# A change to a kernel

A Trainium2 kernel in raw Bass. Each change is traced through the code before it is run; then its result is given, and at the end why.

## The inputs

From the reference program:

~~~python
D_MODEL = 1024
BATCH = 1
SEQ = 256
DEPTH = 2
DEC_BATCH = 8
DEC_SEQ = 8
PAST_LEN = 2048
PAGE_SIZE = 128
D_MIX = D_MODEL
D_SSD = D_MIX // 2
SSD_HEAD_DIM = 64
N_SSD_HEADS = D_SSD // SSD_HEAD_DIM
N_SSD_GROUPS = 2
SSD_HEADS_PER_GROUP = N_SSD_HEADS // N_SSD_GROUPS
D_STATE = 128
CONV_W = 4
CONV_DIM = D_SSD + 2 * N_SSD_GROUPS * D_STATE
D_ATTN = D_MIX - D_SSD
HEAD_DIM = 64
N_Q_HEADS = D_ATTN // HEAD_DIM
N_KV_HEADS = 2
Q_PER_KV = N_Q_HEADS // N_KV_HEADS
KV_DIM = N_KV_HEADS * HEAD_DIM
WINDOW = 128
BLOCK = 128
ROPE_THETA = 10000.0
N_META = 16
META_PAD = (-N_META) % BLOCK
IN_DIM = D_SSD + CONV_DIM + N_SSD_HEADS + D_ATTN + 2 * KV_DIM
D_FF = 2816
N_EXPERTS = 8
TOP_K = 2
MOE_BLOCK = 128
N_DENSE = (DEPTH + 1) // 2
N_MOE = DEPTH // 2
EPS = 1e-6
NEG = -1e30
ATTN_SCALE = HEAD_DIM ** -0.5
kernel_name = 'hymba_ssd_swa_sink_moe_step'
~~~

The reference program's inputs, by name, type and shape:

~~~text
x_prompt: float32 [1, 256, 1024]
x_sample: float32 [8, 8, 1024]
state_ssm: float32 [2, 8, 8, 64, 128]
state_conv: float32 [2, 8, 3, 1024]
cache_meta_k: float32 [2, 8, 16, 2, 64]
cache_meta_v: float32 [2, 8, 16, 2, 64]
cache_win_k: float32 [2, 8, 128, 2, 64]
cache_win_v: float32 [2, 8, 128, 2, 64]
meta_tokens: float32 [16, 1024]
norm_mix_w: float32 [2, 1024]
w_in: float32 [2, 1024, 2312]
conv_w: float32 [2, 4, 1024]
conv_b: float32 [2, 1024]
dt_bias: float32 [2, 8]
a_log: float32 [2, 8]
d_skip: float32 [2, 8]
ssd_norm_w: float32 [2, 512]
q_norm_w: float32 [2, 64]
k_norm_w: float32 [2, 64]
sinks: float32 [2, 8]
attn_norm_w: float32 [2, 512]
w_out: float32 [2, 1024, 1024]
norm_ffn_w: float32 [2, 1024]
w_gate: float32 [1, 1024, 2816]
w_up: float32 [1, 1024, 2816]
w_down: float32 [1, 2816, 1024]
w_router: float32 [1, 1024, 8]
moe_w_gate: float32 [1, 8, 1024, 2816]
moe_w_up: float32 [1, 8, 1024, 2816]
moe_w_down: float32 [1, 8, 2816, 1024]
~~~

## The kernel

This version passes the check below. Parts that the changes do not touch are left out, as marked.

~~~python
from contextlib import ExitStack
import numpy as np
import concourse.bass as bass
from concourse import mybir
F32 = mybir.dt.float32
U32 = mybir.dt.uint32
I32 = mybir.dt.int32
ALU = mybir.AluOpType
ACT = mybir.ActivationFunctionType
AX = mybir.AxisListType
D = 1024
DK = D // 128
LAYERS = 2
META, SEQ = 16, 256
NP = META + SEQ
SB, ST = 8, 8
NT = NP + SB * ST
TILES = ((0, 128), (128, 128), (256, NT - 256))
HEADS, STATE, CONV_W = 8, 128, 4
NPAD = NP + 3 + SB * (ST + 3)
RAWC = NP + (SB + 1) * (ST + 3)
NCONV = NPAD - 3
S0 = NP + 3
WIN = 128
FF = 2816
FC = FF // 128
EXPERTS = 8
SLOTS = 112
ROUTED = NT - META
PASSES = 3
ROWS_OF_RANK = (108, 112, 100, 96, 90, 86, 82, 78)
RANK_AT = (0, 7, 1, 6, 2, 5, 4, 3)
ROWS_AT = tuple(ROWS_OF_RANK[r] for r in RANK_AT)
FIRST_KEY = 4096.0
EPS = 1e-6
NEG = -1e30
# ... lines 37 to 42 stand in the diff
IN_SLABS, OUT_SLABS = 10, 4
FOLDED = (0, 6, 3, 6)
SAMPLE_COLS = ((0, 80, 208), (192, 0, 128))
UPPER = ((0, NT), (128, NT), (256, NT))
UOFF = (0, NT, NT + NT - 128)
UCOLS = NT + (NT - 128) + (NT - 256)
PAIRS = ((0, NP), (128, NP - 128), (256, NT - 256))
POFF = (0, NP, 2 * NP - 128)
PCOLS = 2 * NP - 128 + NT - 256
LOWER = (128, 256, NT)
LOFF = (0, 128, 384)
LCOLS = 128 + 256 + NT
PARAM_ROWS = 64
R_MIX, R_FFN, R_CW, R_CB, R_SSD, R_ATT = 0, 8, 16, 48, 56, 60
def constants():
    t = np.arange(NT)
    seq = np.where(t < NP, 0, 1 + (t - NP) // ST)
    same = seq[:, None] == seq[None, :]
    upper = (same & (t[:, None] <= t[None, :])).astype(np.float32)
    lower = (same & (t[:, None] > t[None, :])).astype(np.float32)
    def rows(a):
        return np.pad(a, ((0, 128 - a.shape[0]), (0, 0)))
    parts = {"ident": np.eye(128, dtype=np.float32)}
    parts["upper"] = np.concatenate([rows(upper[a:a + n, UPPER[i][0]:]) for i, (a, n) in enumerate(TILES)], 1)
    parts["lower"] = np.concatenate([rows(lower[a:a + n, :LOWER[i]]) for i, (a, n) in enumerate(TILES)], 1)
    parts["halves"] = np.kron(np.eye(2), np.ones((64, 64))).astype(np.float32)
    turn = np.zeros((128, 128), np.float32)
    for m in range(128):
        if m % 64 < 32:
            turn[m + 32, m] = -1.0
        else:
            turn[m - 32, m] = 1.0
    parts["turn"] = turn
    pos = np.where(t < NP, t, PAST + (t - NP) % ST).astype(np.float32)
    inv = np.float32(10000.0) ** (-np.arange(32, dtype=np.float32) / np.float32(32))
    ang = (pos[None, :] * inv[np.arange(128) % 32][:, None]).astype(np.float32).astype(np.float64)
    parts["cos"] = np.cos(ang).astype(np.float32)
    parts["sin"] = np.sin(ang).astype(np.float32)
    def mask(ok):
        return rows(np.where(ok, 0.0, NEG).astype(np.float32))
    def prompt(i0, ni, nj):
        i, j = np.arange(i0, i0 + ni)[:, None], np.arange(nj)[None, :]
        return mask((j <= i) & ((j < META) | (i - j < WIN)))
    parts["mask0"] = prompt(0, 128, 128)
    parts["mask1"] = prompt(128, 128, 256)
# ... lines 88 to 97 left out
    parts["expert"] = (np.arange(128)[:, None] % 32 == np.arange(EXPERTS)[None, :]).astype(np.float32)
# ... lines 99 to 116 left out
GROUP = 4
# ... lines 118 to 123 left out
def weight_loads(a, l):
    whole = slice(0, 128)
# ... lines 126 to 128 left out
    rows = w.rearrange("(k p) n -> p k n", p=128)
# ... lines 130 to 132 left out
    for part in range(2):
        slabs.append([(whole, lambda s: s.rearrange("p (k n) -> p k n", k=4), w[512 * part:512 * part + 512, 1544:2056].rearrange("(k p) n -> p k n", p=128))])
# ... lines 135 to 137 left out
    for i in range(2):
        slabs.append([(slice(64 * g, 64 * g + 64), lambda s: s.rearrange("p (k n) -> p k n", k=4),
# ... lines 140 to 159 left out
def hymba_step(nc, a, o):
    fixed = weight_loads(a, 0) + weight_loads(a, 1)
    seen = [0] * RING
    arrives = []
    for n, loads in enumerate(fixed):
        seen[n % RING] += 16 * len(loads)
        arrives.append(seen[n % RING])
    fixed_seen = list(seen)
    FIRST = (0, IN_SLABS + OUT_SLABS + FFN_SLABS)
    MOE0 = len(fixed)
    scope = ExitStack()
    with scope:
# ... lines 172 to 177 left out
        ring = sb("ring", RING * SLAB)
# ... lines 179 to 188 left out
        xg_rows = nc.dram_tensor("xg_rows", [(PASSES * EXPERTS + 1) * SLOTS, D], F32, kind="Internal").ap()
        y_rows = nc.dram_tensor("y_rows", [(PASSES * EXPERTS + 1) * SLOTS, D], F32, kind="Internal").ap()
        crowded = sb("crowded", 1 + EXPERTS, I32)
        order_of = sb("order_of", EXPERTS, U32)
# ... lines 193 to 202 left out
        slots = [ring[:, i * SLAB:(i + 1) * SLAB] for i in range(RING)]
# ... lines 204 to 283 left out
        yT = arena[:, 10864:10864 + DK * SLOTS]
        pick = arena[:, 10864:10864 + 3 * SLOTS].rearrange("p (i s) -> p i s", i=3)
        last_pick = arena[:, 11300:11300 + 3 * SLOTS].rearrange("p (i s) -> p i s", i=3)
        last_rows = arena[0:SLOTS, 8608:8608 + NT]
        xrows = arena[0:SLOTS, 13300:13300 + D]
        blank = arena[0:SLOTS, 10440:10440 + D]
        ysum = arena[:, 14400:14400 + 6 * D].rearrange("p (i c n) -> p i c n", i=3, c=2)
        gsil = [arena[:, 11760 + GROUP * SLOTS * i:11760 + GROUP * SLOTS * (i + 1)] for i in range(2)]
        route = arena[:, 12700:13100]
        w_row = arena[:, 14400:14400 + D]
        ranks = arena[:, 13120:13248]
        logitsT = arena[:, 13300:13300 + NT]
        rstd_t = arena[:, 13110:13113]
        def R(i, n=24, w=8):
            return route[:, i:i + n].rearrange("p (i e) -> p i e", e=w)
        sm = [0]
        def little(n):
            sm[0] += n
            assert sm[0] <= 512
            return small[:, sm[0] - n:sm[0]]
        eps = little(1)
        qkw = [little(1) for _ in range(4)]
        dskip = [little(4) for _ in range(LAYERS)]
        sinks = [little(8) for _ in range(LAYERS)]
        sink_s = [little(2) for _ in range(LAYERS)]
        dtb = [little(8) for _ in range(LAYERS)]
        alog = [little(8) for _ in range(LAYERS)]
        nega = little(8)
        dt = little(24).rearrange("p (i h) -> p i h", i=3)
        dta = little(24).rearrange("p (i h) -> p i h", i=3)
        dw = [little(24) for _ in range(5)]
        cstok = little(24).rearrange("p (i h) -> p i h", i=3)
        wdec = little(24).rearrange("p (i h) -> p i h", i=3)
        sink_c = [little(2) for _ in range(LAYERS)]
        nsink = [little(18) for _ in range(LAYERS)]
        nsink_s = [little(2) for _ in range(LAYERS)]
        nm, es, sums = little(18), little(18), little(18)
        nm_s, es_s, sums_s = little(2), little(2), little(2)
        rstd_y = little(2)
        csrow = rstd[0:8, :]
        ones = sb("ones", 128)
        slab_here = [sem(f"slab_here{i}") for i in range(RING)]
        slab_free = sem("slab_free")
        ident_here, const_here, tokens_here, params_here, small_here, sinks_here = (
            sem(x) for x in ("ident_here", "const_here", "tokens_here", "params_here", "small_here", "sinks_here"))
# ... lines 329 to 334 stand in the diff
        prev_psum, prev_ready = sem("prev_psum"), sem("prev_ready")
        proj_psum, proj_dve, proj_raw, proj_z = sem("proj_psum"), sem("proj_dve"), sem("proj_raw"), sem("proj_z")
        qksq_ready, qksum_psum, qkrstd_ready, qkn_ready, rot_psum, qk_ready = (
            sem(x) for x in ("qksq_ready", "qksum_psum", "qkrstd_ready", "qkn_ready", "rot_psum", "qk_ready"))
        conv_ready, xbc_ready, tail_psum, tail_ready = (sem(x) for x in ("conv_ready", "xbc_ready", "tail_psum", "tail_ready"))
        dt_dve, dt_act, cs_psum, cs_ready, wdec_ready = (
            sem(x) for x in ("dt_dve", "dt_act", "cs_psum", "cs_ready", "wdec_ready"))
        tok_psum, tok_ready, keys_psum, keys_ready = (sem(x) for x in ("tok_psum", "tok_ready", "keys_psum", "keys_ready"))
        tail_cols_ready, qs_ready = sem("tail_cols_ready"), sem("qs_ready")
        score_psum, negmax_ready, exp_ready, probT_psum, probT_even, probT_odd, att_psum = (
            sem(x) for x in ("score_psum", "negmax_ready", "exp_ready", "probT_psum", "probT_even", "probT_odd", "att_psum"))
        c_score_psum, c_negmax_ready, c_exp_ready, c_probT_psum, c_probT_ready, c_few_ready, c_att_psum = (
            sem(x) for x in ("c_score_psum", "c_negmax_ready", "c_exp_ready", "c_probT_psum", "c_probT_ready", "c_few_ready", "c_att_psum"))
        es_ready, ytile_ready, ysq_ready, yscaled, yturn_psum, att_mixed = (
            sem(x) for x in ("es_ready", "ytile_ready", "ysq_ready", "yscaled", "yturn_psum", "att_mixed"))
        s_KT_psum, s_KT_ready, s_score_psum, s_negmax_ready, s_exp_ready, s_prob_ready = (
            sem(x) for x in ("s_KT_psum", "s_KT_ready", "s_score_psum", "s_negmax_ready", "s_exp_ready", "s_prob_ready"))
        s_probT_psum, s_probT_dve, s_probT_act, s_att_psum = (
            sem(x) for x in ("s_probT_psum", "s_probT_dve", "s_probT_act", "s_att_psum"))
        cb_psum, cb_ready, sums_kept, decay_rows_here, decay_exp, M_ready, ypair_psum, y_ready, Bexp_ready = (
            sem(x) for x in ("cb_psum", "cb_ready", "sums_kept", "decay_rows_here", "decay_exp", "M_ready", "ypair_psum", "y_ready", "Bexp_ready"))
        h0T_psum, h0T_act, h0T_dve, xw_ready, pstate_ready, sstate_psum, sstate_ready, half_psum, half_added = (
            sem(x) for x in ("h0T_psum", "h0T_act", "h0T_dve", "xw_ready", "pstate_ready", "sstate_psum", "sstate_ready", "half_psum", "half_added"))
        mixsq_ready, mixsum_psum, mixrstd_ready, mix_ready, out_psum = (
            sem(x) for x in ("mixsq_ready", "mixsum_psum", "mixrstd_ready", "mix_ready", "out_psum"))
        gu_psum, silu_ready, hid_ready, down_psum = sem("gu_psum"), sem("silu_ready"), sem("hid_ready"), sem("down_psum")
        logit_psum, chosen, gates_exp, count_psum, placed = (sem(x) for x in ("logit_psum", "chosen", "gates_exp", "count_psum", "placed"))
        router_ready, raw_psum, raw_kept, xtok_act = (sem(x) for x in ("router_ready", "raw_psum", "raw_kept", "xtok_act"))
        xg_psum, xg_ready = sem("xg_psum"), sem("xg_ready")
        rows_blank, rows_scattered, xrows_here = (sem(x) for x in ("rows_blank", "rows_scattered", "xrows_here"))
        yT_psum, yT_ready, y_psum, ytok_ready, ytok_free, y_stored = (sem(x) for x in ("yT_psum", "yT_ready", "y_psum", "ytok_ready", "ytok_free", "y_stored"))
        y_here = [sem(f"y_here{i}") for i in range(3)]
        xtok_psum, summed, tokens_stored = (sem(x) for x in ("xtok_psum", "summed", "tokens_stored"))
        last_picked, last_psum, last_ready, last_added = (sem(x) for x in ("last_picked", "last_psum", "last_ready", "last_added"))
        dve_step, act_step = sem("dve_step"), sem("act_step")
        def sstate_bank(pr, q):
            return 3 if q and pr < 3 else 0
        block = scope.enter_context(nc.Block())
        first_pass = 0
        def slab(n):
            return slots[n % RING]
        def wait_slab(pe, n):
            pe.wait_ge(slab_here[n % RING], arrives[n])
        @block.sync
        def _(sp):
            xp, xs, mt = a["x_prompt"][0], a["x_sample"].rearrange("b t d -> (b t) d"), a["meta_tokens"]
            sp.dma_start(xtok_in[0:META, 0, :], mt).then_inc(tokens_here, 16)
            sp.dma_start(xtok_in[META:128, 0, :], xp[0:112, :]).then_inc(tokens_here, 16)
            sp.dma_start(xtok_in[:, 1, :], xp[112:240, :]).then_inc(tokens_here, 16)
            sp.dma_start(xtok_in[0:16, 2, :], xp[240:256, :]).then_inc(tokens_here, 16)
            sp.dma_start(xtok_in[16:80, 2, :], xs).then_inc(tokens_here, 16)
            for n, loads in enumerate(fixed):
                if n == 4:
                    sp.dma_start(const[:, 128:], a["const"][:, 128:]).then_inc(const_here, 16)
                if n >= RING:
                    sp.wait_ge(slab_free, n - RING + 1)
                for rows, view, src in loads:
                    sp.dma_start(view(slab(n)[rows, :]), src).then_inc(slab_here[n % RING], 16)
            def expert_rows(k, where):
# ... lines 394 to 400 stand in the diff
                    s = (MOE0 + j) % RING
                    sp.wait_ge(slab_free, k * FFN_SLABS + (MOE0 + j - RING + 1))
                    if j < GU_SLABS:
                        which, k0, nk, c0, cols = gu_slab(j)
                        w = (a["moe_w_gate"], a["moe_w_up"])[which]
                        dst = slots[s].rearrange("p (k n) -> p k n", k=nk)
                        src = w[0, e, 128 * k0:128 * (k0 + nk), c0:c0 + cols].rearrange("(k p) n -> p k n", p=128)
                    else:
                        r0 = 256 * (j - GU_SLABS)
                        dst = slots[s].rearrange("p (r n) -> p r n", r=2)
                        src = a["moe_w_down"][0, e, r0:r0 + 256, :].rearrange("(r p) n -> p r n", p=128)
                    n = dst.shape[1]
                    for i in range(PARTS):
                        if n >= PARTS:
# ... lines 415 to 428 stand in the diff
                sp.wait_ge(summed, done + 1)
                sp.dma_start(yp[0:112, :], x_tok[META:128, 0, :]).then_inc(tokens_stored, 16)
                sp.wait_ge(summed, done + 2)
                sp.dma_start(yp[112:240, :], x_tok[:, 1, :]).then_inc(tokens_stored, 16)
                sp.wait_ge(summed, done + 3)
                sp.dma_start(yp[240:256, :], x_tok[0:16, 2, :]).then_inc(tokens_stored, 16)
                sp.dma_start(ys, x_tok[16:80, 2, :]).then_inc(tokens_stored, 16)
            outputs(0)
            sp.wait_ge(tokens_stored, 16 * 4)
            with sp.If(fullest > 0):
# ... lines 439 to 445 stand in the diff
        def _(pool):
            pool.memset(ones[:, :], 1.0).then_inc(set_up, 1)
            pool.memset(small[:, :], 0.0).then_inc(set_up, 1)
            pool.wait_ge(set_up, 2)
            pool.memset(eps, EPS).then_inc(set_up, 1)
            with nc.allow_non_contiguous_dma(reason="small tables"):
                def fold_squares(n):
                    sq = squares[n]
                    for k in range(1, FOLDED[n] + 1):
                        pool.wait_ge(squares_ready, DK * n + k + 1)
                        if k > 1:
                            pool.wait_ge(squares_added, sum(FOLDED[:n]) + k - 1)
                        nc.gpsimd.tensor_tensor(sq[:, 0, :], sq[:, 0, :], sq[:, k, :], ALU.add).then_inc(squares_added, 1)
                def sample_caches(l, half):
                    bs = slice(4 * half, 4 * half + 4)
                    pool.dma_start(winK[half], a["cache_win_k"][l, bs].rearrange("b w g d -> w b (g d)")).then_inc(caches_here[half], 16)
                    pool.dma_start(winV[half], a["cache_win_v"][l, bs].rearrange("b w g d -> w b (g d)")).then_inc(caches_here[half], 16)
                def meta_caches(l):
                    pool.dma_start(metK[:, :], a["cache_meta_k"][l].rearrange("b w g d -> (b w) (g d)")).then_inc(caches_here[0], 16)
                    pool.dma_start(metV[:, :, :], a["cache_meta_v"][l].rearrange("(h b) w g d -> (b w) h (g d)", h=2)).then_inc(caches_here[0], 16)
                def load_conv_rows(l):
                    pool.dma_start(conv_rows[0:24, :], a["state_conv"][l].rearrange("b r n -> (b r) n")).then_inc(conv_rows_here, 16)
                def load_tables(l):
                    for g in range(2):
                        half = slice(64 * g, 64 * g + 64)
                        pool.dma_start(qkw[2 * l][half, :], a["k_norm_w"][l].rearrange("(d o) -> d o", o=1)).then_inc(small_here, 16)
                        pool.dma_start(qkw[2 * l + 1][half, :], a["q_norm_w"][l].rearrange("(d o) -> d o", o=1)).then_inc(small_here, 16)
                        pool.dma_start(dskip[l][half, :], a["d_skip"][l][g:8:2].partition_broadcast(64)).then_inc(small_here, 16)
                    pool.dma_start(sinks[l], a["sinks"][l].partition_broadcast(128)).then_inc(small_here, 16)
                    pool.dma_start(dtb[l], a["dt_bias"][l].partition_broadcast(128)).then_inc(small_here, 16)
                    pool.dma_start(alog[l], a["a_log"][l].partition_broadcast(128)).then_inc(small_here, 16)
                load_conv_rows(0)
                pool.wait_ge(set_up, 3)
                pool.wait_ge(xin_psum, 4)
                load_tables(0)
                pool.wait_ge(proj_psum, 1)
                for l in range(LAYERS):
                    if l:
                        pool.wait_ge(hid_ready, 1)
                        load_conv_rows(l)
                        pool.wait_ge(small_here, 16 * 9 * l)
                        load_tables(l)
                        pool.memset(blank[:, :], 0.0).then_inc(set_up, 1)
                        pool.wait_ge(set_up, 4)
                        pool.dma_start(xg_rows.rearrange("(s r) d -> s r d", s=SLOTS), bc(blank, 1, PASSES * EXPERTS + 1)).then_inc(rows_blank, 16)
                        pool.dma_start(y_rows.rearrange("(s r) d -> s r d", s=SLOTS), bc(blank, 1, PASSES * EXPERTS + 1)).then_inc(rows_blank, 16)
# ... lines 492 to 495 left out
                    for kind, src, dst in (("k", a["cache_win_k"], o["s_win_k"]), ("v", a["cache_win_v"], o["s_win_v"])):
                        pool.dma_start(dst[l, :, 0:WIN - ST].rearrange("b w g d -> b w (g d)"),
                                       src[l, :, ST:WIN].rearrange("b w g d -> b w (g d)")).then_inc(outputs_stored, 16)
# ... lines 499 to 531 left out
                    if l:
# ... lines 533 to 537 left out
                        nc.gpsimd.tensor_tensor(router[:, :, 0:EXPERTS], wdt, bc(params[:, r0:r0 + DK], 2, EXPERTS), ALU.mult).then_inc(router_ready, 1)
# ... lines 539 to 564 left out
                def rows_back(rows, paced=False):
                    for i, (t0, n) in enumerate(TILES):
                        for c in range(2):
                            if paced:
                                pool.wait_ge(gu_psum, 2 * FC + 2 * GROUPS * (EXPERTS - 1) + 7 + 2 * i + c)
# ... lines 570 to 572 left out
                for k in range(EXPERTS - 1):
                    expert_rows(k, RANK_AT[k], k)
# ... lines 575 to 577 left out
                with pool.If(fullest > 0):
                    with pool.Fori(1, PASSES) as b:
                        with pool.Fori(0, EXPERTS) as e:
                            expert_rows(b * EXPERTS + e, b * EXPERTS + e, b * EXPERTS + e - 1)
# ... lines 582 to 590 left out
        def _(pe):
            mm = nc.tensor.matmul
            owed = [0]
            def pay(ins):
                if owed[0]:
                    ins.then_inc(slab_free, 1)
                    owed[0] -= 1
                return ins
# ... lines 599 to 604 left out
            def norm_sums(n):
                first = FOLDED[n]
                if first:
                    pe.wait_ge(squares_added, sum(FOLDED[:n + 1]))
                for k in (0, *range(first + 1, DK)):
                    pe.wait_ge(squares_ready, DK * n + k + 1)
                    i = mm(bank[0][:, 0:NT], ones[:, :], squares[n][:, k, :], start=(k == 0), stop=(k == DK - 1))
                    if k < DK - 1:
                        pay(i)
                i.then_inc(sum_psum, 1)
            pe.wait_ge(ident_here, 16)
            pe.wait_ge(set_up, 3)
            pe.wait_ge(tokens_here, 80)
# ... lines 618 to 625 left out
            for l in range(LAYERS):
# ... lines 627 to 634 left out
                def column_chunk(out, w, c0):
                    for k in range(DK):
                        ins = mm(out, w[:, k, c0:c0 + 128], hnT[:, k, :], start=(k == 0), stop=(k == DK - 1))
                        if k < DK - 1:
                            pay(ins)
# ... lines 640 to 654 left out
                for c in range(4):
                    if c >= 2:
                        pe.wait_ge(proj_dve, 7 * l + (2 if c == 2 else 3))
                    for k in range(DK):
# ... lines 659 to 663 left out
                        if k < DK - 1:
                            pay(ins)
                    ins.then_inc(proj_psum, 1)
                    owed[0] += 2 * (c == 3)
                def dense(j, part):
                    if j % 2 == 0 and part == 0:
                        wait_slab(pe, s0 + 4 + j // 2)
                    if part == 0:
                        if j < 2:
                            pe.wait_ge(proj_dve, 7 * l + 6 + j)
                        elif j < 10:
# ... lines 675 to 677 left out
                    for k in range(4 * part, 4 * part + 4):
                        ins = mm(bank[1 + j % 2][:, 0:NT], sl(4 + j // 2)[:, k, 128 * (j % 2):128 * (j % 2) + 128], hnT[:, k, :], start=(k == 0), stop=(k == DK - 1))
                        if k < DK - 1:
                            pay(ins)
                    if part:
                        ins.then_inc(proj_psum, 1)
                        owed[0] += j % 2
                def head_sums(n):
                    pe.wait_ge(const_here, 16)
# ... lines 687 to 695 left out
                def running_sums():
                    pe.wait_ge(dt_dve, 3 * (l + 1))
                    for i, (t0, n) in enumerate(TILES):
                        mm(bank[6][0:8, UPPER[i][0]:NT], dta[0:n, i, :], upper[0:n, UOFF[i]:UOFF[i] + NT - t0], start=(i == 0), stop=(i == 2), skip_group_check=True)
# ... lines 700 to 717 left out
                def scores(hd):
                    c, g = hd // 2, hd % 2
                    h = slice(64 * g, 64 * g + 64)
# ... lines 721 to 736 left out
                def attend(hd):
                    c, g = hd // 2, hd % 2
                    h, cols = slice(64 * g, 64 * g + 64), slice(128 * c + 64 * g, 128 * c + 64 * g + 64)
# ... lines 740 to 746 left out
                def last_scores():
                    pe.wait_ge(keys_ready, 2 * l + 2)
                    pe.wait_ge(qk_ready, 5 * (l + 1))
                    for g in range(2):
                        h = slice(64 * g, 64 * g + 64)
# ... lines 752 to 767 left out
                def attend_last():
# ... lines 769 to 771 left out
                    for g in range(2):
                        h, out = slice(64 * g, 64 * g + 64), bank[7][:, 64 * g:64 * g + 64]
# ... lines 774 to 790 left out
                def sample_scores(half):
# ... lines 792 to 799 left out
                    for g in range(2):
                        h = slice(64 * g, 64 * g + 64)
# ... lines 802 to 825 left out
                def turn_tails(half):
# ... lines 827 to 831 left out
                    for k in range(4 * half, 4 * half + 4):
                        ins = nc.tensor.transpose(bank[7][0:27, 128 * (k % 4):128 * (k % 4) + 128], tail_cols[:, k, :], ident)
                        if k % 4 < 3:
                            pay(ins)
                    ins.then_inc(tail_psum, 1)
                def sample_attend(half):
# ... lines 838 to 840 left out
                    for g in range(2):
                        h, cols = slice(64 * g, 64 * g + 64), slice(128 * g, 128 * g + 128)
                        out = bank[0][h, 128 * half:128 * half + 128]
                        mm(out, metV[:, half, h], sprobT_met[:, cols], start=True, stop=False, skip_group_check=True)
                        mm(out, vtok[0:80, 2, h], sprobT_new[0:80, cols], start=False, stop=False, skip_group_check=True)
                        for b in range(4):
                            ins = mm(out[:, 32 * b:32 * b + 32], winV[half][:, b, h], sprobT_win[:, 128 * g + 32 * b:128 * g + 32 * b + 32],
                                     start=False, stop=(b == 3), skip_group_check=True)
# ... lines 849 to 921 left out
                def outputs_of_pair(pr):
# ... lines 923 to 926 left out
                    for hh in range(2):
                        h = 2 * pr + hh
                        pe.wait_ge(M_ready, 8 * l + h + 1)
                        for j, (j0, nj) in enumerate(TILES):
                            i0, ni = PAIRS[j]
                            mm(Y[64 * hh:64 * hh + 64, i0:i0 + ni], xdt[0:nj, j, 64 * h:64 * h + 64],
                               decay[h % 4][0:nj, POFF[j]:POFF[j] + ni], start=(j == 0), stop=False, skip_group_check=True)
                    pe.wait_ge(h0T_act, n + 1)
                    pe.wait_ge(h0T_dve, n + 1)
                    for b in range(SB):
                        for hh in range(2):
                            ins = mm(Y[64 * hh:64 * hh + 64, NP + 8 * b:NP + 8 * b + 8], h0T[pr % 2][:, b, 64 * hh:64 * hh + 64],
                                     Cgrown[pr % 2][:, hh, 8 * b:8 * b + 8], start=False, stop=(b == SB - 1), skip_group_check=True)
                    ins.then_inc(ypair_psum, 1)
                def attention_part(i, where):
# ... lines 942 to 944 left out
                    for k in range(4):
                        ins = mm(bank[where][:, 0:NT], w[:, k, 128 * (i % 4):128 * (i % 4) + 128], mixT[:, 4 + k, :], start=(k == 0), stop=(k == 3))
                        if k < 3:
                            pay(ins)
# ... lines 949 to 955 left out
                def ssd_part(i, where, ks):
# ... lines 957 to 959 left out
                    for k in ks:
                        ins = mm(bank[where][:, 0:NT], w[:, k, 128 * (i % 4):128 * (i % 4) + 128], mixT[:, k, :], start=(k == 0), stop=(k == 3))
                        if k < 3:
                            pay(ins)
# ... lines 964 to 966 left out
                def raw_logits(ks):
                    for k in ks:
                        j = k % 4
                        ins = mm(bank[3][32 * j:32 * j + 32, 0:NT], router[:, k, :], xT[:, k, :], start=(k < 4), stop=(k >= 4), skip_group_check=True)
# ... lines 971 to 1074 left out
                if l == 0:
                    f0 = IN_SLABS + OUT_SLABS
                    for f in range(FC):
                        for w in range(2):
# ... lines 1079 to 1085 left out
                            for k in range(DK):
# ... lines 1087 to 1089 left out
                                if k < DK - 1:
                                    pay(ins)
                            ins.then_inc(gu_psum, 1)
                            owed[0] += f % 2
                    for half in range(2):
                        for f in range(FC):
# ... lines 1096 to 1100 left out
                            for i in range(4):
# ... lines 1102 to 1108 left out
                                else:
                                    pay(ins)
# ... lines 1111 to 1122 left out
            pe.wait_ge(rstd_ready, 4)
            for i, (t0, n) in enumerate(TILES):
                ins = mm(bank[0][0:n, 400 + i:401 + i], rstd_f[0:1, t0:t0 + n], ones[0:1, 0:1], start=True, stop=True)
            ins.then_inc(count_psum, 1)
            half_rows(0, 1)
            for i in range(3):
                n = TILES[i][1]
                ins = mm(bank[3][:, 0:8], ones[0:n, :], m[0:n, i, :], start=(i == 0), stop=(i == 2))
            ins.then_inc(count_psum, 1)
            half_rows(1, 1)
            pe.wait_ge(xtok_act, 1)
            half_rows(2, 1)
            pe.wait_ge(placed, 1)
            for c in range(DK):
                if c % 4 == 0:
                    pe.wait_ge(xtok_act, 3 + 3 * (c // 4))
                if c == 6:
                    pe.wait_ge(placed, 2)
                for i, (t0, n) in enumerate(TILES):
                    ins = mm(bank[(0, 5, 4, 3)[c // 2]][:, ROWS_AT[0] * (c % 2):ROWS_AT[0] * (c % 2) + ROWS_AT[0]], x_tok[0:n, i, 128 * c:128 * c + 128], pick[0:n, i, 0:ROWS_AT[0]], start=(i == 0), stop=(i == 2))
                    if i < 2:
                        pay(ins)
                if c % 2:
                    ins.then_inc(xg_psum, 1)
            pe.wait_ge(placed, 2)
            def turn_rows(k, rows):
                pe.wait_ge(xrows_here, 16 * k + 16)
                for c in range(DK):
                    ins = nc.tensor.transpose(bank[c // 4][:, rows * (c % 4):rows * (c % 4) + rows], xrows[0:rows, 128 * c:128 * c + 128], ident[0:rows, 0:rows])
                    if c % 4 == 3:
                        ins.then_inc(xg_psum, 1)
                    else:
                        pay(ins)
            def expert_pass(k, rows, rows_next, first=False):
                pe.wait_ge(xg_ready, 2 * k + 2)
                xg = xg_[:, 0:DK * rows].rearrange("p (k s) -> p k s", k=DK)
                hid = hid_[:, 0:FC * rows].rearrange("p (f s) -> p f s", f=FC)
                for g in range(GROUPS):
                    nf = min(GROUP, FC - GROUP * g)
                    if g >= 2:
                        pe.wait_ge(hid_ready, k * GROUPS + (FC + g - 1))
                    elif g == 1 and not first:
                        pe.wait_ge(ytok_ready, 2 * k)
                    for w in range(2):
                        into = bank[((3, 4), (2, 7))[g % 2][w]]
                        held = [4 * g + 2 * w, 4 * g + 2 * w + 1] if nf == GROUP else [WIDE + w]
# ... lines 1169 to 1184 stand in the diff
                    pe.wait_ge(last_picked, 1)
                    for i, (t0, n) in enumerate(TILES):
                        ins = nc.tensor.transpose(bank[0][0:ROWS_AT[-1], t0:t0 + n], last_pick[0:n, i, 0:ROWS_AT[-1]], ident[0:n, 0:n])
                    ins.then_inc(last_psum, 1)
                for f in range(FC):
# ... lines 1190 to 1196 stand in the diff
                    for c in range(DK):
                        for half in range(2):
                            part, col = slice(64 * half, 64 * half + 64), 128 * c + 64 * half
                            ins = mm(bank[5 + c // 4][part, rows * (c % 4):rows * (c % 4) + rows], weights[:, col:col + 64], hid[:, f, :],
                                     start=(f == 0 and c % 4 == 0), stop=(f == FC - 1), skip_group_check=True)
                        if f == FC - 1 and c % 4 == 3:
                            ins.then_inc(yT_psum, 1)
                        elif c < DK - 1:
                            pay(ins)
                    owed[0] += f % 2
                if first:
                    pe.wait_ge(last_ready, 1)
                if rows_next:
                    turn_rows(k, rows_next)
                pe.wait_ge(ytok_free, k + 1)
                pe.wait_ge(yT_ready, 2 * k + 2)
                for c in range(DK):
                    ins = nc.tensor.transpose(bank[(2, 7)[c // 4]][0:rows, 128 * (c % 4):128 * (c % 4) + 128], yT[:, rows * c:rows * c + rows], ident)
                    if c % 4 == 3:
                        ins.then_inc(y_psum, 1)
                    else:
                        pay(ins)
                assert owed[0] == 0
            for k in range(EXPERTS):
                expert_pass(k, ROWS_AT[k], ROWS_AT[k + 1] if k < EXPERTS - 1 else 0, first=(k == 0))
            pe.wait_ge(ytok_ready, 2 * EXPERTS)
            for i, (t0, n) in enumerate(TILES):
                for half in range(2):
                    mm(bank[(3, 4, 5, 6, 2, 7)[2 * i + half]][0:n, :], last_rows[0:ROWS_AT[-1], t0:t0 + n], ytok[0:ROWS_AT[-1], 512 * half:512 * half + 512], start=True, stop=True).then_inc(last_psum, 1)
            pe.wait_ge(placed, 3)
            fullest = pe.value_load(crowded[0:1, 0:1], min_val=0, max_val=8 * NT)
            with pe.If(fullest > 0):
                pe.wait_ge(last_added, 3)
                pe.wait_ge(summed, 3)
                turn_rows(EXPERTS - 1, SLOTS)
                with pe.Fori(1, PASSES) as b:
                    with pe.Fori(0, EXPERTS) as e:
                        expert_pass(b * EXPERTS + e, SLOTS, SLOTS)
        @block.scalar
        def _(act):
            step = [0]
            def link(ins):
                step[0] += 1
                ins.then_inc(act_step, 1)
                act.wait_ge(act_step, step[0])
# ... lines 1242 to 1246 left out
            with nc.allow_non_contiguous_dma(reason="small tables"):
                act.dma_start(ident, a["const"][:, 0:128]).then_inc(ident_here, 16)
                prow = conv_[:, 128:256]
                for l in range(LAYERS):
                    r = PARAM_ROWS * l
                    def row(r0, n, src):
                        act.dma_start(prow[r + r0:r + r0 + n, :], src).then_inc(params_here, 16)
# ... lines 1254 to 1274 left out
            for l in range(LAYERS):
# ... lines 1276 to 1294 left out
                def raw_chunk(j):
# ... lines 1296 to 1298 left out
                    src = bank[1 + j % 2]
                    f(raw[:, j, 3:NP + 3], src[:, 0:NP], ACT.Copy)
                    f(raw[:, j, S0:NPAD].rearrange("p (b t) -> p b t", t=ST + 3)[:, :, 3:ST + 3],
                      src[:, NP:NT].rearrange("p (b t) -> p b t", t=ST), ACT.Copy).then_inc(proj_raw, 1)
# ... lines 1303 to 1470 left out
            def expert_pass(k, rows, rows_next):
                for g in range(GROUPS):
                    nf = min(GROUP, FC - GROUP * g)
                    act.wait_ge(gu_psum, 2 * k * GROUPS + (2 * FC + 2 * g + 1))
                    act.wait_ge(hid_ready, k * GROUPS + (FC + g - 1))
                    f(gsil[g % 2][:, 0:nf * rows], bank[(3, 2)[g % 2]][:, 0:nf * rows], ACT.Silu).then_inc(silu_ready, 1)
# ... lines 1477 to 1488 left out
            for k in range(EXPERTS):
                expert_pass(k, ROWS_AT[k], ROWS_AT[k + 1] if k < EXPERTS - 1 else 0)
            act.wait_ge(placed, 3)
            fullest = act.value_load(crowded[0:1, 0:1], min_val=0, max_val=8 * NT)
            with act.If(fullest > 0):
                rows_turned(EXPERTS - 1, SLOTS)
                with act.Fori(1, PASSES) as b:
                    with act.Fori(0, EXPERTS) as e:
                        expert_pass(b * EXPERTS + e, SLOTS, SLOTS)
        @block.vector
        def _(dve):
# ... lines 1500 to 1517 left out
            for l in range(LAYERS):
# ... lines 1519 to 1567 left out
                def turned(n):
                    t = tmp2[n % 2]
                    dve.wait_ge(const_here, 16)
# ... lines 1571 to 1718 left out
                def weighted(pr):
                    cols = slice(128 * pr, 128 * pr + 128)
# ... lines 1721 to 1844 left out
            v.tensor_scalar(nowhere, is_meta, float(2 * EXPERTS), None, ALU.mult)
            link(v.tensor_tensor(route[:, 300:316], ident[:, 0:META], iota[:, 0:META], ALU.mult))
            link(v.tensor_reduce(route[:, 395:396], route[:, 300:316], AX.X, ALU.add))
            for c in range(2):
                ins = v.tensor_scalar(aside[:, c:c + 1], is_meta, float(PASSES * EXPERTS * SLOTS + META * c), route[:, 395:396], ALU.mult, ALU.add)
# ... lines 1850 to 1892 left out
            v.tensor_copy(crowded[0:1, 1:1 + EXPERTS], order_of[0:1, :])
# ... lines 1894 to 1903 left out
            v.tensor_scalar(is_last, rank, float(RANK_AT[-1]), None, ALU.is_equal)
# ... lines 1905 to 1912 left out
            for b in range(1, PASSES):
                link(v.tensor_scalar(over, slot0, float(SLOTS * b), float(SLOTS * (EXPERTS - 1)), ALU.is_ge, ALU.mult))
# ... lines 1915 to 1949 left out
            def expert_pass(k, rows, rows_next, first=False, last=False):
                for g in range(GROUPS):
                    nf = min(GROUP, FC - GROUP * g)
                    dve.wait_ge(silu_ready, k * GROUPS + (FC + g + 1))
                    dve.wait_ge(gu_psum, 2 * k * GROUPS + (2 * FC + 2 * g + 2))
                    v.tensor_tensor(hid_[:, GROUP * rows * g:GROUP * rows * g + nf * rows], gsil[g % 2][:, 0:nf * rows], bank[(4, 7)[g % 2]][:, 0:nf * rows], ALU.mult).then_inc(hid_ready, 1)
# ... lines 1956 to 1958 left out
                if first:
# ... lines 1960 to 1967 left out
            for k in range(EXPERTS):
                expert_pass(k, ROWS_AT[k], ROWS_AT[k + 1] if k < EXPERTS - 1 else 0, first=(k == 0), last=(k == EXPERTS - 1))
            for i, (t0, n) in enumerate(TILES):
                for half in range(2):
                    dve.wait_ge(last_psum, 2 + 2 * i + half)
                    cols = slice(512 * half, 512 * half + 512)
# ... lines 1974 to 1979 left out
            with dve.If(fullest > 0):
                rows_turned(EXPERTS - 1, SLOTS)
                with dve.Fori(1, PASSES) as b:
                    with dve.Fori(0, EXPERTS) as e:
                        expert_pass(b * EXPERTS + e, SLOTS, SLOTS)
                rows, main, past = route[:, 384:390], route[:, 360:366], route[:, 366:372]
                link(v.tensor_scalar(main, rows, float(EXPERTS * SLOTS), None, ALU.is_lt))
                link(v.tensor_scalar(past, rows, float(-RANK_AT[-1] * SLOTS), None, ALU.add))
# ... lines 1988 to 2010 left out
    arrays, ins, outs = {}, {}, {}
# ... lines 2012 to 2014 left out
        ins[name] = nc.dram_tensor(f"in_{name}", x.shape, F32, kind="ExternalInput").ap()
# ... lines 2016 to 2022 left out
~~~

## The check

Each version is built for the chip and then run in the instruction-level simulator with its race detector on. The run must end, and the outputs must be finite and agree with the reference within bounds. A version can fail by a data race, a semaphore race, a deadlock, NaN or inf, wrong values, a read of memory that it has not written, or a refusal by the build. The simulator fills memory that was never written with NaN and refuses most reads of bytes that still belong to an earlier tile.

## Change 1, to the kernel above

~~~diff
--- before.py
+++ after.py
@@ -37,6 +37,7 @@
 PAST = 2048
 RING, SLAB = 11, 2048
 PARTS = 4
+RESTS = 3
 GU_SLABS = FC
 DOWN_SLABS = FC // 2
 FFN_SLABS = GU_SLABS + DOWN_SLABS
@@ -329,6 +330,7 @@
         conv_rows_here, caches_here, router_here = sem("conv_rows_here"), [sem(f"caches_here{i}") for i in range(2)], sem("router_here")
         h0_here = [sem(f"h0_here{i}") for i in range(4)]
         states_stored, kv_stored, outputs_stored = [sem(f"states_stored{i}") for i in range(2)], sem("kv_stored"), sem("outputs_stored")
+        rest_here, rest_seen = (ident_here, const_here, tokens_here), (16, 16, 80)
         set_up, params_psum = sem("set_up"), sem("params_psum")
         xin_psum, xT_ready = sem("xin_psum"), sem("xT_ready")
         squares_ready, squares_added, sum_psum, rstd_ready, hn_ready = (sem(x) for x in ("squares_ready", "squares_added", "sum_psum", "rstd_ready", "hn_ready"))
@@ -394,7 +396,13 @@
                 sp.wait_ge(rows_scattered, 16 * 3 * 2)
                 sp.wait_ge(xg_psum, 2 * k + 4)
                 sp.dma_start(xrows, xg_rows.rearrange("(k s) d -> k s d", s=SLOTS)[where]).then_inc(xrows_here, 16)
-            def expert_slabs(k, e, rows_at):
+            def half_landed(k, j, half):
+                s = (MOE0 + j) % RING
+                if half:
+                    sp.wait_ge(rest_here[j % RESTS], k * (8 * PARTS * FFN_SLABS // RESTS) + (rest_seen[j % RESTS] + 8 * PARTS * (j // RESTS + 1)))
+                else:
+                    sp.wait_ge(slab_here[s], k * (8 * PARTS * FFN_SLABS // RING) + (fixed_seen[s] + 8 * PARTS * (j // RING + 1)))
+            def expert_slabs(k, e, rows_at, first=False, again=False):
                 for j in range(FFN_SLABS):
                     if j == 18 and rows_at is not None:
                         expert_rows(k, rows_at)
@@ -415,14 +423,20 @@
                             part = (slice(0, 128), slice(n // PARTS * i, n // PARTS * (i + 1)), slice(0, dst.shape[2]))
                         else:
                             part = (slice(0, 128), slice(i // 2, i // 2 + 1), slice(512 * (i % 2), 512 * (i % 2) + 512))
-                        sp.dma_start(dst[part], src[part]).then_inc(slab_here[s], 16)
+                        if again and i == 2:
+                            half_landed(k, j - 2, 1)
+                        elif not again and i == 0 and not (first and j < 2):
+                            half_landed(k, j - 2, 1)
+                        elif not again and i == 2 and not (first and j < 1):
+                            half_landed(k, j - 1, 0)
+                        sp.dma_start(dst[part], src[part]).then_inc(slab_here[s] if i < PARTS // 2 else rest_here[j % RESTS], 16)
             for k in range(EXPERTS):
                 if k:
                     sp.wait_ge(placed, 3)
                     e = sp.value_load(crowded[0:1, 1 + RANK_AT[k]:2 + RANK_AT[k]], min_val=0, max_val=EXPERTS - 1)
                 else:
                     e = 0
-                expert_slabs(k, e, RANK_AT[k + 1] if k < EXPERTS - 1 else None)
+                expert_slabs(k, e, RANK_AT[k + 1] if k < EXPERTS - 1 else None, first=(k == 0))
             fullest = sp.value_load(crowded[0:1, 0:1], min_val=0, max_val=8 * NT)
             yp, ys = o["y_prompt"][0], o["y_sample"].rearrange("b t d -> (b t) d")
             def outputs(done):
@@ -439,7 +453,7 @@
                 expert_rows(EXPERTS - 1, EXPERTS)
                 with sp.Fori(1, PASSES) as b:
                     with sp.Fori(0, EXPERTS) as e:
-                        expert_slabs(b * EXPERTS + e, e, b * EXPERTS + e + 1)
+                        expert_slabs(b * EXPERTS + e, e, b * EXPERTS + e + 1, again=True)
                 outputs(3)
                 sp.wait_ge(tokens_stored, 16 * 8)
         @block.gpsimd
@@ -1169,16 +1183,18 @@
                         for j in held:
                             which, k0, nk, c0, cols = gu_slab(j)
                             s = (MOE0 + j) % RING
-                            pe.wait_ge(slab_here[s], k * (16 * PARTS * FFN_SLABS // RING) + (fixed_seen[s] + 16 * PARTS * (j // RING + 1)))
                             weights = slots[s].rearrange("p (k n) -> p k n", k=nk)
-                            for fi in range(nf):
-                                for c in range(nk):
-                                    for half in range(2):
-                                        part, col = slice(64 * half, 64 * half + 64), 128 * fi + 64 * half
-                                        ins = mm(into[part, rows * fi:rows * fi + rows], weights[:, c, col:col + 64], xg[:, k0 + c, :],
-                                                 start=(k0 + c == 0 and fi == 0), stop=(k0 + c == DK - 1), skip_group_check=True)
-                                    if fi < nf - 1 or c < nk - 1:
-                                        pay(ins)
+                            for fi, c in [(fi, c) for upto in range(2) for fi in range(nf) for c in range(nk // 2 * upto, nk // 2 * (upto + 1))]:
+                                if fi == 0 and c == 0:
+                                    pe.wait_ge(slab_here[s], k * (8 * PARTS * FFN_SLABS // RING) + (fixed_seen[s] + 8 * PARTS * (j // RING + 1)))
+                                if fi == 0 and c == nk // 2:
+                                    pe.wait_ge(rest_here[j % RESTS], k * (8 * PARTS * FFN_SLABS // RESTS) + (rest_seen[j % RESTS] + 8 * PARTS * (j // RESTS + 1)))
+                                for half in range(2):
+                                    part, col = slice(64 * half, 64 * half + 64), 128 * fi + 64 * half
+                                    ins = mm(into[part, rows * fi:rows * fi + rows], weights[:, c, col:col + 64], xg[:, k0 + c, :],
+                                             start=(k0 + c == 0 and fi == 0), stop=(k0 + c == DK - 1), skip_group_check=True)
+                                if fi < nf - 1 or c < nk - 1:
+                                    pay(ins)
                             owed[0] += 1
                         ins.then_inc(gu_psum, 1)
                 if first:
@@ -1190,7 +1206,9 @@
                     j = GU_SLABS + f // 2
                     s = (MOE0 + j) % RING
                     if f % 2 == 0:
-                        pe.wait_ge(slab_here[s], k * (16 * PARTS * FFN_SLABS // RING) + (fixed_seen[s] + 16 * PARTS * (j // RING + 1)))
+                        pe.wait_ge(slab_here[s], k * (8 * PARTS * FFN_SLABS // RING) + (fixed_seen[s] + 8 * PARTS * (j // RING + 1)))
+                    else:
+                        pe.wait_ge(rest_here[j % RESTS], k * (8 * PARTS * FFN_SLABS // RESTS) + (rest_seen[j % RESTS] + 8 * PARTS * (j // RESTS + 1)))
                     if f % GROUP == 0:
                         pe.wait_ge(hid_ready, k * GROUPS + (FC + f // GROUP + 1))
                     weights = slots[s].rearrange("p (r n) -> p r n", r=2)[:, f % 2, :]
~~~

### Trace

1. The diff, in order.
 - `RESTS = 3` is added.
 - `rest_here, rest_seen` alias `ident_here`, `const_here`, `tokens_here`, with bases 16, 16, 80.
 - `half_landed` is added on SP, and `expert_slabs` gains `first` and `again`.
 - The slab DMA loop gains waits. Parts 0 and 1 increment `slab_here[s]`, parts 2 and 3 increment `rest_here[j % 3]`.
 - The two callers pass `first=(k == 0)` and `again=True`.
 - The PE gate/up loop runs in two halves of `c`, with a wait before each half.
 - The PE down loop waits on `slab_here` for even `f` and on `rest_here` for odd `f`.

2. Constants. `FFN_SLABS` is 22 + 11 = 33. Each half slab is two DMAs of 16, so 32, which is `8 * PARTS`. Per expert each ring slot takes three slabs, 96, and `8 * 4 * 33 // 11` is 96. Each rest semaphore takes eleven slabs, 352, and `8 * 4 * 33 // 3` is 352. Both divisions are exact.

3. Bases. `ident_here` gets one DMA of 16 from ACT. `const_here` gets one DMA in the printed SP stream at `n == 4`, 16. `tokens_here` gets five DMAs, 80. These equal `rest_seen`, and the printed waits `pe.wait_ge(ident_here, 16)`, `(tokens_here, 80)` and `(const_here, 16)` use the same totals. Increments of these names in left-out lines cannot be seen.

4. Can a new increment help meet an old wait? Each fixed layer loads 14 slabs and layer 0 another 33, so `MOE0` is 14 + 33 + 14 = 61. The first expert slab waits for `slab_free >= 61 - 11 + 1 = 51`. PE gives those increments well into layer 1, after waiting for the identity and tokens in full at its start and for the constants in `head_sums` of layer 0. The new increments are therefore issued only once each base has been reached. An old wait for 16 or 80 executed later finds it already true by the original DMAs. That closes the aliasing.

5. Do two DMAs of different slabs mix on one rest semaphore? The Trainium skill's DMA page warns that two DMAs in flight on one semaphore can satisfy a wait early, and that only the full count proves landing. Normal mode, k = 0:
 - Slab 0: no waits. Parts 2, 3 go to rest 0.
 - Slab 1: i=2 waits slab 0's first half. Rest 1.
 - Slab 2: i=0 waits slab 0's rest, `rest_here[0] >= 16 + 32 = 48`. Rest 2.
 - Slab 3: i=0 waits slab 1's rest, `rest_here[1] >= 48`. Its rest goes to semaphore 0, whose slab 0 part was seen landed at slab 2.
 - In general rest j follows the observed landing of rest j-3, at slab j-1. Only one slab's two DMAs are open per semaphore, and the wait wants both.

6. Boundary of experts, k = 1, j = 0. `half_landed(1, -2, 1)` picks `-2 % 3 = 1` and needs 352 + 16 + 32 * (-1 + 1) = 368. Slab 31 of expert 0 is 31 % 3 = 1 and ends at 16 + 32 * 11 = 368. `half_landed(1, -1, 0)` picks slot 60 % 11 = 5 and needs 96 + `fixed_seen[5]`. Slab 32 sits in 93 % 11 = 5 and ends at `fixed_seen[5]` + 96. For j = 1, `-1 % 3 = 2`, needing 352 + 80 = 432, and slab 32 ends there. Python's floor division gives the right values.

7. The `again` mode. k starts at 8. At j = 0, i = 2 the wait is rest 1 at 8 * 352 + 16, slab 31 of expert 7. Rest 0's last user, slab 30, was seen landed at slab 32's i = 0. At j = 1 the wait is slab 32's rest, before j = 2 reuses semaphore 2. Later trips have the same order. First halves here have no SP landing wait, but slot reuse still goes through `sp.wait_ge(slab_free, ...)`, which follows PE's wait on the slab 11 earlier, so those increments are also separated. Last trip, k = 23, j = 32: 23 * 352 + 80 + 352 = 8528 on rest 2. The Trainium skill does not give a semaphore ceiling.

8. May SP increment for j+3 before PE waits on rest j? Yes, up to ring depth. PE's wait is a threshold already reached by slab j's own two DMAs, because j+3 is issued only after SP saw that full count. No other increment can stand in for a missing one.

9. Which bytes does each half cover? Gate/up slabs in groups 0 to 4 have nk = 4, with `n // PARTS = 1`: parts 0, 1 are c = 0, 1 and parts 2, 3 are c = 2, 3. The `WIDE + w` slabs have nk = 8 (2048 / 256): parts cover two chunks each, so c = 0..3 then 4..7. PE waits for the rest at `fi == 0 and c == nk // 2`, which is 2 or 4. All second-half reads follow it. Down slabs have n = 2, so `slice(i // 2, i // 2 + 1)` puts row 0 in parts 0, 1 and row 1 in parts 2, 3. PE reads row `f % 2`, with even f on `slab_here` and odd f on `rest_here`. The halves match.

10. PSUM with the new matmul order. The bank receives `fi` 0..3 at c = 0, 1, then again at c = 2, 3. `start` is true only at k0 + c == 0, fi == 0, still the first matmul per half of partitions. The Trainium skill's PSUM page says such a matmul clears the bank's bits in the quadrants written, and a later flagless one overwrites a clear column and adds to a set one. Partitions 0-63 and 64-127 are separate quadrants, each cleared once. Columns of fi = 1 are first overwritten at c = 0 and then accumulated. Sums are complete after the second slab.

11. The last instruction of each slab. The list ends at fi = nf - 1, c = nk - 1, so `ins` carrying `gu_psum` is the final matmul. Exactly that position skips `pay`, leaving 15 payments possible per slab for one debt. `slab_free` for slab j is attached to slab j+1's first matmul, and the Trainium skill says matmuls complete in program order. The write over slab j cannot overtake its readers.

12. Can the waits form a cycle? `half_landed` depends only on DMAs already issued, whose own preconditions are past. Before slab j, SP needs slab j-11 freed, which PE pays in slab j-10, already issued whole. For slab 0 of the experts the same holds for fixed slabs. `expert_rows` at j == 18 keeps its waits and gains none. No cycle.

13. Weighing. No new buffer or operand appears. The riskiest new access is the PE read of `weights[:, nk // 2, ...]` from DMAs counted on a reused semaphore shared by every third slab. It is closed by `half_landed(k, j - 2, 1)` on SP, together with PE's full-count wait. Leftover risk lies in how the checker treats `ident_here`, first raised by an ACT-issued DMA and now by SP ones, and in unseen uses of the three names. The forecast is a pass.

Verdict before the run: it passes the check (chance of passing: 85 in 100).

### Result

The version passed the check. It also gave the right result on a Trainium2 chip.

## Why change 1 passed

A near version failed with a semaphore race:

~~~text
SemaphoreRace: SP (I-188) waits for semaphore $106 slab_here6 >= 96, which can be met by SP (I-177) (incremented it to 96) and also by SP (I-180) (incremented it to 144): on hardware the wait may pass after either.
~~~

From that version to this one (the hunks that bear on the fault; 4 others are left out):

~~~diff
--- before.py
+++ after.py
@@ -331,4 +331,5 @@
         h0_here = [sem(f"h0_here{i}") for i in range(4)]
         states_stored, kv_stored, outputs_stored = [sem(f"states_stored{i}") for i in range(2)], sem("kv_stored"), sem("outputs_stored")
+        rest_here, rest_seen = (ident_here, const_here, tokens_here), (16, 16, 80)
         set_up, params_psum = sem("set_up"), sem("params_psum")
         xin_psum, xT_ready = sem("xin_psum"), sem("xT_ready")
@@ -396,12 +397,11 @@
                 sp.wait_ge(xg_psum, 2 * k + 4)
                 sp.dma_start(xrows, xg_rows.rearrange("(k s) d -> k s d", s=SLOTS)[where]).then_inc(xrows_here, 16)
-            def paced_by(k, j, i, first):
-                back = PARTS * j + i - UNDER_WAY
-                jb, ib = back // PARTS, back % PARTS
-                if first and jb < 0:
-                    return
-                s = (MOE0 + jb) % RING
-                sp.wait_ge(slab_here[s], k * (16 * PARTS * FFN_SLABS // RING) + (fixed_seen[s] + 16 * PARTS * (jb // RING) + 16 * (ib + 1)))
-            def expert_slabs(k, e, rows_at, first=False):
+            def half_landed(k, j, half):
+                s = (MOE0 + j) % RING
+                if half:
+                    sp.wait_ge(rest_here[j % RESTS], k * (8 * PARTS * FFN_SLABS // RESTS) + (rest_seen[j % RESTS] + 8 * PARTS * (j // RESTS + 1)))
+                else:
+                    sp.wait_ge(slab_here[s], k * (8 * PARTS * FFN_SLABS // RING) + (fixed_seen[s] + 8 * PARTS * (j // RING + 1)))
+            def expert_slabs(k, e, rows_at, first=False, again=False):
                 for j in range(FFN_SLABS):
                     if j == 18 and rows_at is not None:
@@ -424,6 +424,11 @@
                         else:
                             part = (slice(0, 128), slice(i // 2, i // 2 + 1), slice(512 * (i % 2), 512 * (i % 2) + 512))
-                        paced_by(k, j, i, first)
-                        sp.dma_start(dst[part], src[part]).then_inc(slab_here[s], 16)
+                        if again and i == 2:
+                            half_landed(k, j - 2, 1)
+                        elif not again and i == 0 and not (first and j < 2):
+                            half_landed(k, j - 2, 1)
+                        elif not again and i == 2 and not (first and j < 1):
+                            half_landed(k, j - 1, 0)
+                        sp.dma_start(dst[part], src[part]).then_inc(slab_here[s] if i < PARTS // 2 else rest_here[j % RESTS], 16)
             for k in range(EXPERTS):
                 if k:
~~~

The delicate place is SP's waits on partly loaded slabs. In the near version all four parts of a slab incremented `slab_here[s]`, and `paced_by` waited for `16 * (ib + 1)` above the slab's start. The first expert slab uses slot 61 % 11 = 6, so for part 0 the wait is `fixed_seen[6]` + 16. The message's 96 therefore implies a base of 80. The four parts take the count to 96, 112, 128 and 144, so I-177 is likely part 0 and I-180 part 3. All four may be in flight, and 96 does not show that part 0 landed. The message states this rule, and the DMA skill page says the same of DMAs that share a semaphore.

Here `then_inc(slab_here[s] if i < PARTS // 2 else rest_here[j % RESTS], 16)` puts two DMAs on each count, and `half_landed` waits for both, `8 * PARTS` = 32. Before slab j's rest reuses a semaphore, SP has seen rest j-3 land, through `half_landed(k, j - 2, 1)` two slabs after that rest was issued. A first half reuses its ring semaphore only after `slab_free`, which PE pays after waiting on the old slab. The borrowed semaphores start at 16, 16 and 80, counts PE has already waited for.

The trace in hindsight. The forecast was right; step 5 decided it, with steps 6 and 7 carrying the order across experts and into the loops.

Step 11: "attached to slab j+1's first matmul" is false. `pay(ins)` stands after `for half in range(2)`, so the increment rides on the second matmul; the ordering holds. The debt of an expert's last down slab is not paid in a slab at all, which also makes step 12's "PE pays in slab j-10" false there: it rides on the next paying transpose, in `turn_rows` or among the `yT` transposes. No cycle follows, since the `xrows` load that `turn_rows` waits for is issued by SP at `j == 18` of the same expert.

Step 4: "well into layer 1" overstates. Slabs 0 to 46 belong to layer 0, so the 51st increment frees slab 50, the fourth of layer 1's fourteen; the argument needs only the waits of layer 0 and holds.

Step 10: "Partitions 0-63 and 64-127 are separate quadrants" is false. Each range is two 32-partition quadrants; the ranges stay disjoint.

Step 9 inferred nk = 4 and nk = 8 without the left-out `gu_slab`, and step 3 could not see left-out uses of the borrowed semaphores. The pass settles for the checker the doubts of step 13 about those uses and about ACT and SP both raising `ident_here`; the chip result was also right.

To carry over. When DMA waits become finer than a whole slab, check that every wait counts in full each DMA on that semaphore that may be open with those it waits for, and that the next user of the semaphore is issued only after the wait or after the counted DMAs were seen to land, across loop boundaries too.
